# A change to a kernel

A Trainium2 kernel in Tile. Each change is traced through the code before it is run; then its result is given, and at the end why.

## The inputs

From the reference program:

~~~python
D_MODEL = 1024
BATCH = 1
SEQ = 512
DEPTH = 2
GRID_W = 64
CTX_LEN = 256
N_EVEN = (DEPTH + 1) // 2
N_ODD = DEPTH // 2
HEAD_DIM_A = 64
E_A = D_MODEL
HEADS_A = E_A // HEAD_DIM_A
E_B = D_MODEL
LORA_W = 64
LORA_A = 64
SHORT_CONV = 3
E_C = 2 * D_MODEL
CONF_CONV = 31
PROJ_EVEN = 4 * E_A + 4 * E_B
EVEN_SPLITS = [E_A, 2 * E_A, 3 * E_A, 4 * E_A, 4 * E_A + E_B, 4 * E_A + 2 * E_B, 4 * E_A + 3 * E_B]
RMS_EPS = 1e-6
LN_EPS = 1e-5
GN_EPS = 64e-5
kernel_name = "hybrid_rwkv7_shortconv_conformer_dit"
_drawn_inputs = setup_inputs
def setup_inputs(seed: int = 0) -> dict:
    key = jax.random.key(seed)
    ks = iter(jax.random.split(key, 40))
    nrm = lambda shape, s: jax.random.normal(next(ks), shape, jnp.float32) * s
    uni = lambda shape, lo, hi: jax.random.uniform(next(ks), shape, jnp.float32, lo, hi)
    D = D_MODEL
    return {
        "x": nrm((BATCH, SEQ, D), 1.0),
        "c": nrm((BATCH, D), 1.0),
        "ctx": nrm((BATCH, CTX_LEN, D), 1.0),
        "c_ctx": nrm((D,), 1.0),
        "mod_w": nrm((DEPTH, D, 3 * D), 0.5 * D ** -0.5),
        "mod_b": nrm((DEPTH, 3 * D), 0.01),
        "g_pre": 1.0 + nrm((DEPTH, D), 0.02),
        "g_post": 1.0 + nrm((DEPTH, D), 0.02),
        "ev_w_in": nrm((N_EVEN, D, PROJ_EVEN), D ** -0.5),
        "ev_w_out": nrm((N_EVEN, E_A + E_B, D), (E_A + E_B) ** -0.5),
        "ev_mu_rkv": uni((N_EVEN, 3, E_A), 0.0, 1.0),
        "ev_mu_wa": uni((N_EVEN, 2, D), 0.0, 1.0),
        "ev_w0": uni((N_EVEN, 2, E_A), -6.0, -0.5),
        "ev_w1": nrm((N_EVEN, 2, D, LORA_W), D ** -0.5),
        "ev_w2": nrm((N_EVEN, 2, LORA_W, E_A), 0.5 * LORA_W ** -0.5),
        "ev_a0": nrm((N_EVEN, 2, E_A), 0.1),
        "ev_a1": nrm((N_EVEN, 2, D, LORA_A), D ** -0.5),
        "ev_a2": nrm((N_EVEN, 2, LORA_A, E_A), 0.5 * LORA_A ** -0.5),
        "ev_k_k": 0.85 + nrm((N_EVEN, E_A), 0.05),
        "ev_k_a": 1.0 + nrm((N_EVEN, E_A), 0.05),
        "ev_r_k": nrm((N_EVEN, 2, HEADS_A, HEAD_DIM_A), 0.1),
        "ev_lnx_w": 1.0 + nrm((N_EVEN, E_A), 0.02),
        "ev_lnx_b": nrm((N_EVEN, E_A), 0.01),
        "ev_sc_w": nrm((N_EVEN, SHORT_CONV, E_B), SHORT_CONV ** -0.5),
        "od_w_in": nrm((N_ODD, D, 3 * E_C), D ** -0.5),
        "od_dw_w": nrm((N_ODD, CONF_CONV, E_C), CONF_CONV ** -0.5),
        "od_dw_b": nrm((N_ODD, E_C), 0.01),
        "od_ln_w": 1.0 + nrm((N_ODD, E_C), 0.02),
        "od_ln_b": nrm((N_ODD, E_C), 0.01),
        "od_w_out": nrm((N_ODD, E_C, D), E_C ** -0.5),
    }
def setup_inputs(seed=0):
    import zlib
    import numpy as np
    out = dict(_drawn_inputs(seed))
    spreads = {}
    factors = {'mod_b': 3.266,
     'g_pre': 3.867,
     'g_post': 6.965,
     'ev_mu_wa': 3.896,
     'ev_w1': 6.425,
     'ev_w2': 6.448,
     'ev_a0': 7.632,
     'ev_k_k': 22.088,
     'ev_k_a': 2.817,
     'ev_lnx_w': 200.0,
     'ev_lnx_b': 200.0,
     'od_dw_b': 8.0,
     'od_ln_w': 133.541,
     'od_ln_b': 200.0,
     'ctx': 3.237,
     'c_ctx': 7.036}
    for name, (base, spread) in spreads.items():
        noise = np.random.default_rng([zlib.crc32(name.encode()), seed]).standard_normal(out[name].shape)
        drawn = base * np.exp(spread * noise) if base else spread * noise
        out[name] = __import__('jax').numpy.asarray(drawn.astype(out[name].dtype))
    for name, factor in factors.items():
        out[name] = (out[name] * factor).astype(out[name].dtype)
    return out
~~~

## The kernel

This version passes the check below. Parts that the changes do not touch are left out, as marked.

~~~python
import math
from contextlib import ExitStack, nullcontext
import concourse.bass as bass
import concourse.tile as tile
from concourse import mybir
from concourse._compat import with_exitstack
F32 = mybir.dt.float32
F32R = mybir.dt.float32r
AF = mybir.ActivationFunctionType
ALU = mybir.AluOpType
PSUM = bass.MemoryType.PSUM
DRAM = bass.MemoryType.DRAM
P = 128
D = 1024
KT = 8
SEQ = 512
CTX = 256
TOK = CTX + SEQ
NPAIR = 8
CH = 64
NCTX = CTX // CH
NLAT = SEQ // CH
NCH = NCTX + NLAT
EC = 2048
NDFT = 79
NPROD = 119
LIGHT_AFTER = ((0, None, 0), (None, 1, 4))
HEAVY_AFTER = ((3, None, 3, 2), (5, None, None, None))
CONV_AFTER = (0, 2, 7, 6)
PA_ORDER = ((0, 1), (1, 0), (1, 1), (0, 0))
HEAVY = ("ANB", "ANBV")
STAGE = ("KLSMVHvF", "OPLSMHF", "OSPLMHFC")
FILL_R = (0, 0, 2, 3, 4, 4, 4, 4)
FILL_Z = (0, 1, 1, 1, 3, 3, 3, 3)
ZR = (slice(0, 64), slice(64, 128))
KAPPA = math.exp(-0.5)
RMS_EPS = 1e-6
LN_EPS = 1e-5
GN_EPS = 64e-5
COLS = ([("c", 8), ("c_ctx", 8)],
# ... lines 41 to 45 left out
def kernel_body(ctx: ExitStack, tc: tile.TileContext, I: dict, out: bass.AP):
    nc = tc.nc
    V, S, G, T = nc.vector, nc.scalar, nc.gpsimd, nc.tensor
    def mm(o, lhsT, rhs, start, stop):
        env["pe"] = T.matmul(o, lhsT, rhs, start=start, stop=stop)
        return env["pe"]
    def mm3(o, ah, al, bh, bl, start, stop, go=mm):
        go(o, ah, bh, start, False)
        go(o, ah, bl, False, False)
        go(o, al, bh, False, stop)
    cp = ctx.enter_context(tc.tile_pool(name="cp", bufs=1))
    dp = ctx.enter_context(tc.tile_pool(name="dp", bufs=1, space=DRAM))
    def const(name, shape, dt=F32):
        return cp.tile(shape, dt, tag=name, name=name)
    ident = const("ident", [P, P])
    epsr = const("epsr", [P, 4])
    G.memset(epsr[:, 0:1], RMS_EPS)
# ... lines 63 to 65 left out
    G.memset(ones, 1.0)
    nc.sync.dma_start(ident, I["ident"])
    colsrc = {
        "g_pre0": I["g_pre"][0], "mod_b0": I["mod_b"][0], "c": I["c"][0], "c_ctx": I["c_ctx"],
# ... lines 70 to 80 left out
        for nm, n in grp:
            colpos[nm] = (gi, off, n)
            off += n
    def col(nm, j, n=1):
        gi, off, _ = colpos[nm]
        return colt[gi][:, off + j : off + j + n]
# ... lines 87 to 93 left out
    ysp = dp.tile([16, P, SEQ], F32, tag="ysp", name="ysp")
    psp = dp.tile([NPAIR, 4, P, SEQ], F32, tag="psp", name="psp")
    x1d = dp.tile([4, P, D], F32, tag="x1d", name="x1d")
    h0d = dp.tile([NPAIR, P, P], F32, tag="h0d", name="h0d")
    dwd = dp.tile([NPROD, EC], F32, tag="dwd", name="dwd")
    gvd = dp.tile([2, D], F32, tag="gvd", name="gvd")
    ps = ctx.enter_context(tc.tile_pool(name="ps", bufs=1, space=PSUM))
    w_in = I["ev_w_in"][0]
    wo = I["ev_w_out"][0]
    ORDER = list(range(8, 16)) + list(range(8))
    env = {"lo": V, "first": False}
    def bank(name, tag):
        return ps.tile([P, 512], F32, tag=tag, name=name, bufs=2 if tag in ("at", "zo") else 1)
    def hilo(src, raw, hi, lo, eng=nc.sync):
        if eng:
            eng.dma_start(raw if len(src.shape) == 2 else raw.rearrange("p (k c) -> p k c", c=src.shape[2]), src)
        else:
            raw = src
        S.copy(hi, raw)
        env["lo"].tensor_tensor(out=lo, in0=raw, in1=hi, op=ALU.subtract)
        return hi, lo
    def outproj(m0, tags, ks, held, early=lambda k: (None, None, None), between={}):
        acc = [[bank(f"o{m0 + m}{n}", tags[2 * m + n]) for n in range(2)] for m in range(2)]
        for k in ks:
            y, yr, ws = early(k)
            if y is None:
                y = op.tile([P, 512], F32R, tag="y", name=f"y{m0}_{k}", bufs=4)
# ... lines 121 to 123 left out
            else:
                if yr is None:
                    yr = op.tile([P, 256], F32, tag="yr", name=f"yr{m0}_{k}", bufs=4)
                hilo(ysp[k, :, m0 * P : m0 * P + 2 * P], yr, yh, yl)
            if k not in held:
                if ws is None:
                    ws = [op.tile([P, D], F32, tag="wr", name=f"wr{m0}_{k}", bufs=3)] + [
                        op.tile([P, D], F32R, tag="w", name=f"w{x}{m0}_{k}", bufs=6) for x in "hl"]
# ... lines 132 to 139 left out
                between[k]()
        return acc
    l0, rs = ExitStack(), ExitStack()
    flip = {"mm": 0, "at": 0}
    I32 = mybir.dt.int32
    RMAGIC = float(0x5F3759DF - (1 << 22) - (1 << 31))
    def ps_mm(name):
        flip["mm"] ^= 1
        return ps.tile([P, 512], F32, tag=f"mm{flip['mm']}", name=name)
    def ps_at(name):
        return ps.tile([P, 512], F32, tag="at", name=name, bufs=2)
    cvp = l0.enter_context(tc.tile_pool(name="cvp", bufs=1, reuse_waits="tile"))
    hlp = rs.enter_context(tc.tile_pool(name="hlp", bufs=1, reuse_waits="tile", side="right"))
    wp = rs.enter_context(tc.tile_pool(name="wp", bufs=2, reuse_waits="tile", side="right"))
    wk = l0.enter_context(tc.tile_pool(name="wk", bufs=1, reuse_waits="tile"))
    NBUF = {"tmp": 3, "bon": 3, "AR": 6, "BK": 2, "BKt": 4, "UV": 2, "E": 2, "PC0": 4, "PC1": 4, "rnq": 2,
            "H": 2}
    SIZE = {"AR": D, "BK": 1536, "BKt": D, "UV": 2 * D, "O": 768, "X": D, "E": 4 * D, "P": 528, "H": 256, "HP": 256,
            "h0": 256, "PC0": 8, "PC1": 8, "rnq": 48, "xtmp": 144}
    def w(tag, name, dt=F32):
        return wk.tile([P, SIZE.get(tag, 512)], dt, tag=tag, name=name, bufs=NBUF.get(tag, 1))
    def ch3(t, x=CH):
        return t.rearrange("p (c x) -> p c x", x=x)
    def small(name, shape):
        return cvp.tile(shape, F32, tag=name, name=name)
# ... lines 165 to 168 left out
    maskE = small("maskE", [P, 3, P])
    scm = small("scm", [P, NLAT * 66])
    sg = small("sg", [P, NLAT, 66])
    cx = small("cx", [P, NLAT, 66])
    Nt = small("Nt", [P, 16, 32])
    ss6 = small("ss6", [P, 16])
    mwB = [cvp.tile([P, SEQ], F32, tag=f"{t}{z}", name=f"mwb{t}{z}") for t in ("tanhl", "xal") for z in range(2)]
    lorl = []
    class Rows:
        def __init__(self, tiles):
            self.tiles = tiles
        def __getitem__(self, key):
            p, kt, c = key
            return self.tiles[kt // 4][p, kt % 4, c]
    hlat = tuple(Rows([hlp.tile([P, 4, SEQ], F32R, tag=t + "0", name=t + "0")]) for t in ("hlh", "hll"))
    mwH = [hlp.tile([P, 4, SEQ], F32, tag=t + "1", name="mw" + t) for t in ("hlh", "hll")]
    hlp.tile([P, 8], F32, tag="pad", name="padh")
# ... lines 186 to 189 left out
    uhs = [ps.tile([P, 512], F32, tag=f"uh{i}", name=f"uh{i}") for i in range(2)]
    half = {}
    def hc(nmh, j):
        return hcol[:, half[nmh] + j : half[nmh] + j + 1]
    def start():
        def rows(gi, eng):
            rw = w(("P", "k_", "v_", "r_")[gi], f"rows{gi}")
            n_all = 0
            for nm, n in COLS[gi]:
                src = colsrc[nm]
                while len(src.shape) > 1:
                    src = src.rearrange("a b -> (a b)" if len(src.shape) == 2 else "a b c -> (a b c)")
                eng.dma_start(rw[n_all : n_all + n, 0:P], src.rearrange("(a b) -> a b", b=P))
                n_all += n
            return rw, n_all
        def turn(gi, rw, n_all):
            pt = ps_at(f"rowsT{gi}")
            T.transpose(pt[:, :n_all], rw[:n_all, 0:P], ident[:n_all, :n_all])
            V.tensor_copy(colt[gi], pt[:, :n_all])
        turn(0, *rows(0, nc.scalar))
        S.activation(s2[:, :, 0], col("c", 0, 8), AF.Silu)
        S.activation(s2[:, :, 1], col("c_ctx", 0, 8), AF.Silu)
        dft = w("xtmp", "dft")[:31, :NPROD]
        tokt = [w("AR", f"tok{j}") for j in range(6)]
        for j in range(6):
            nc.sync.dma_start(tokt[j], I["ctx"][0, j * P : (j + 1) * P, :] if j < 2 else
                              I["x"][0, (j - 2) * P : (j - 1) * P, :])
        uvt = [w("UV", f"uvt{k}") for k in range(2)]
        mws = [E1[:, D * q : D * q + D] for q in range(4)] + [w("X", "mw4"), uvt[1][:, D : 2 * D], uvt[0][:, D : 2 * D]]
        mws = [t.rearrange("p (s c) -> p s c", s=2) for t in mws]
# ... lines 220 to 229 left out
        for n in range(4):
            ns = slice(n * 512, n * 512 + 512)
            dww = w("lwh", "dww3") if n == 3 else cvp.tile([P, SEQ], F32, tag=("cg", "yb", "gz")[n], name=f"dww{n}")
            nc.gpsimd.dma_start(dww[:31], I["od_dw_w"][0, :, ns])
            pw = ps_mm(f"pwh{n}") if n % 2 else uhs[n // 2]
            mm(pw[:NPROD], dft, dww[:31], True, True)
            wh = w(("kk", "kd", "a", "lwl")[n], f"wh{n}")
            with tc.issue_after(sq_.ins):
# ... lines 238 to 241 left out
        def mod_half(a, homes):
            mp = ps.tile([P, 512], F32, tag="zo", name=f"mp{a}", bufs=2)
            V.memset(mp, 0.0)
            mps = []
            for i in range(4):
                for kt in (2 * i, 2 * i + 1):
                    env["last"] = nc.sync.dma_start(mws[homes[kt]], mods[kt * P : (kt + 1) * P, :, a])
                go = pinned()
                for q in (2, 3, 0, 1):
                    kt = 2 * i + q // 2
                    with tc.high_priority() if q != 2 else nullcontext():
                        mp_ = go(mp[32 * q : 32 * q + 2, :], s2[:, kt, :], mws[homes[kt]][:, q % 2], i == 0, i == 3)
                mps.append(mp_.ins)
            return mp, mps
        def mod_cols(a, mp):
# ... lines 257 to 259 left out
            mt = ps.tile([P, 512], F32, tag="zo", name=f"mt{a}", bufs=2)
# ... lines 261 to 272 left out
        def turned(a, mps):
            for kt in range(4 * a, 4 * a + 4):
                for i, (j0, nj, o0) in enumerate(((0, 2, 1), (2, 4, 259))):
                    pt = ps_mm(f"xt{kt}{i}") if kt % 2 else uhs[i]
                    with tc.issue_after(mps[kt // 2]):
                        for j in range(nj):
                            T.transpose(pt[:, j * P : (j + 1) * P], tokt[j0 + j][:, kt * P : (kt + 1) * P], ident)
                    (V.tensor_copy if i else S.copy)(hp[kt][:, o0 : o0 + nj * P], pt[:, : nj * P])
        def made(a):
            for kt in range(4 * a, 4 * a + 4):
                for (z, n, d0) in ((1, CTX, 1), (0, SEQ, 259)):
                    hv = hp[kt][:, d0 : d0 + n]
                    dh_, dl_ = (hch, hcl) if z else hlat
                    S.activation(dh_[:, kt, :], hv, AF.Identity, scale=gsc0[:, kt, z : z + 1], bias=modc0[:, kt, z : z + 1])
                    if z == 0 and kt % 2:
                        S.activation(hv, hv, AF.Identity, scale=gsc0[:, kt, z : z + 1], bias=modc0[:, kt, z : z + 1])
                    else:
                        V.tensor_scalar(out=hv, in0=hv, scalar1=gsc0[:, kt, z : z + 1],
                                        scalar2=modc0[:, kt, z : z + 1], op0=ALU.mult, op1=ALU.add)
                    V.tensor_tensor(out=dl_[:, kt, :], in0=hv, in1=dh_[:, kt, :], op=ALU.subtract)
# ... lines 293 to 308 left out
        for h, t in zip(hlat, ("hlh", "hll")):
            h.tiles.append(hlp.tile([P, 4, SEQ], F32R, tag=t + "1", name=t + "1"))
        made(1)
        first_w["spectra"] = whs, mps[-1]
        V.tensor_scalar(out=omu, in0=col("mu_rkv", 0, 24), scalar1=-1.0, scalar2=1.0, op0=ALU.mult, op1=ALU.add)
        V.tensor_scalar(out=hmu, in0=col("mu_rkv", 0, 24), scalar1=0.5, scalar2=None, op0=ALU.mult)
        V.tensor_scalar(out=owa, in0=col("mu_wa", 0, 16), scalar1=-1.0, scalar2=1.0, op0=ALU.mult, op1=ALU.add)
        V.tensor_scalar(out=hwa, in0=col("mu_wa", 0, 16), scalar1=0.5, scalar2=None, op0=ALU.mult)
        V.tensor_scalar(out=hka, in0=col("k_a", 0, 8), scalar1=0.5, scalar2=None, op0=ALU.mult)
        V.tensor_scalar(out=oka, in0=hka, scalar1=-1.0, scalar2=1.0, op0=ALU.mult, op1=ALU.add)
# ... lines 319 to 337 left out
    def lora(hp, w1, between):
        pwl, pal = (ps.tile([P, 512], F32, tag="zo", name=n, bufs=2) for n in ("pwl", "pal"))
# ... lines 340 to 354 left out
        lorl.extend([cvp.tile([P, SEQ], F32R, tag=f"{t}{z}", name=f"{t}{z}") for z in range(2)] for t in ("tanhl", "xal"))
# ... lines 356 to 365 left out
    def lo_for(nm):
        env["lo"] = V
    def w_half(src, name):
        raw = wp.tile([P, 512], F32, tag="wr", name="wr" + name, bufs=2)
        hi, lo = (wp.tile([P, 512], F32R, tag="w" + x, name=f"w{x}{name}", bufs=3) for x in "hl")
        with tc.high_priority() if env["first"] else nullcontext():
            return hilo(src, raw, hi, lo)
    def early_w(cb, raw):
        res = []
        for b in range(2):
            t = w("AR", f"wk1{b}", F32R)
            src = w_in[512 * b : 512 * b + 512, cb * P : (cb + 1) * P].rearrange("(k p) c -> p k c", p=P)
            res.append(hilo(src, raw[:, 512 * b : 512 * b + 512], t[:, 0:512], t[:, 512:1024]))
        return res
    def load_w(cb, name):
        lo_for(name)
        src = w_in[:, cb * P : (cb + 1) * P].rearrange("(k p) c -> p k c", p=P)
        return [w_half(src[:, 4 * b : 4 * b + 4, :], f"{name}{b}") for b in range(2)]
    def proj(wt, o, h):
        for kt in range(KT):
            ks = slice(kt % 4 * P, kt % 4 * P + P)
            wh, wl = wt[kt // 4]
            mm3(o, wh[:, ks], wl[:, ks], h[0][:, kt, :], h[1][:, kt, :], kt == 0, kt == KT - 1)
    def shifted(pl, res, p, which):
        j, n = which * 8 + p, pl.shape[1]
        S.activation(res, pl, AF.Copy, scale=omu[:, j : j + 1])
        V.scalar_tensor_tensor(out=res[:, 1:n], in0=pl[:, 0 : n - 1], scalar=hmu[:, j : j + 1],
                               in1=res[:, 1:n], op0=ALU.mult, op1=ALU.add)
        V.scalar_tensor_tensor(out=res[:, 0 : n - 1], in0=pl[:, 1:n], scalar=hmu[:, j : j + 1],
                               in1=res[:, 0 : n - 1], op0=ALU.mult, op1=ALU.add)
    def project(p, which, rc=None, between=None):
        nm = "rkv"[which] + str(p)
# ... lines 398 to 408 left out
        rl = cvp.tile([P, SEQ], F32, tag=tag, name="l" + nm)
        shifted(pl, rl, p, which)
        nc.gpsimd.dma_start(psp[p, which], rl)
    def state(lat, x):
        ps_ = [x] if lat else [2 * x, 2 * x + 1]
        m = SEQ // len(ps_)
        return {"lat": lat, "nm": ("l" if lat else "c") + str(x), "p": x,
                "parts": [(p, slice(j * m, (j + 1) * m)) for j, p in enumerate(ps_)]}
    def prep_ctx(b, between=None, st=None, kinds=(1, 2), inner=None, js=(0, 1)):
        st = st or state(False, b)
        for which in kinds:
            nm = "rkv"[which]
            if nm not in st:
                st[nm] = w("r_" if which == 1 and b % 2 else nm + "_", nm + st["nm"])
            for p, cs in [st["parts"][j] for j in js]:
                project(p, which, st[nm][:, cs], inner)
                if between:
                    between()
        return st
    def prep_lat(p):
        st = state(True, p)
        st["H"] = w("h0", f"h0_{p}")[:, 0:P].rearrange("p (z x) -> p z x", z=2)
        for which in (1, 2, 0):
            t = w("rkv"[which] + "_", "rkv"[which] + st["nm"])
            nc.gpsimd.dma_start(t, psp[p, which])
            st["rkv"[which]] = t
        nc.gpsimd.dma_start(st["H"], h0d[p].rearrange("p (z x) -> p z x", z=2))
        return st
    def anchored(st, i):
        es = ExitStack()
        if st is not None and i is not None:
            for x in st["anc"][min(i, len(st["anc"]) - 1)]:
                es.enter_context(tc.issue_after(x))
        return es
    def rsqrt(y, hx, u):
        V.tensor_scalar(out=y.bitcast(I32), in0=hx.bitcast(I32), scalar1=-0.5, scalar2=RMAGIC, op0=ALU.mult, op1=ALU.add)
        for _ in range(3):
            V.tensor_tensor(out=u, in0=y, in1=y, op=ALU.mult)
            V.tensor_tensor(out=u, in0=u, in1=hx, op=ALU.mult)
            V.scalar_tensor_tensor(out=y, in0=u, scalar=1.5, in1=y, op0=ALU.subtract, op1=ALU.mult)
    def light(st, an=None, mid=None):
        la = LIGHT_AFTER[an is not None and an["lat"]]
        with anchored(an, la[0]):
            light0(st)
        for z in range(2):
            with anchored(an, la[z + 1]):
                lightz(st, z)
            if z == 0 and mid:
                mid()
    def light0(st):
        lat, nm, parts = st["lat"], st["nm"], st["parts"]
# ... lines 460 to 477 left out
        def low_(i, z, name):
            pl = ps_at(name)
            if lat:
                mm(pl, lwh[:, i, z, :], lorl[i][z], True, False)
                mm(pl, lwl[:, i, z, :], lorl[i][z], False, True)
            else:
                rows = slice(64 * z, 64 * z + 64)
                for lw, (_, cs) in zip(lws, parts):
                    mm(pl[:, cs], lw[rows, i, :], lorc[i][rows, :], True, True)
            return pl
        sq = w("tmp", "sq" + nm)
        for p, cs in parts:
# ... lines 490 to 496 left out
        V.tensor_scalar(out=hx, in0=ct.rearrange("p (a b) -> p a b", b=32)[:, :, 0], scalar1=1e-24, scalar2=0.5,
                        op0=ALU.max, op1=ALU.mult)
# ... lines 499 to 502 left out
        for p, cs in parts:
# ... lines 504 to 509 left out
    bufs = {}
    def buf(tag, st, z=0):
        key = (tag, st["lat"], st["p"] % 2, z)
        if key not in bufs:
            if tag == "E" and not st["lat"]:
                t = E1[:, st["p"] % 2 * 2 * D : st["p"] % 2 * 2 * D + 2 * D]
            else:
                t = w(tag, "%s%d%d%d" % key)
            bufs[key] = t.rearrange("p (h q x) -> p h q x", h=2, q=16) if tag == "E" else ch3(t, P)
        return bufs[key]
    def lightz(st, z):
        lat, nm, parts, low, kk = (st[x] for x in ("lat", "nm", "parts", "low", "kk"))
# ... lines 522 to 524 left out
        for p, cs in parts:
# ... lines 526 to 531 left out
        for p, cs in parts:
# ... lines 533 to 539 left out
        S.activation(cumf, cumf, AF.Exp, scale=-0.5 * KAPPA)
        PC = w(f"PC{z}", f"PC{nm}{z}")
# ... lines 542 to 544 left out
        for p, cs in parts:
            S.activation(kd[:, cs], a[:, cs], AF.Identity, scale=hka[:, p : p + 1], bias=oka[:, p : p + 1])
        V.tensor_tensor(out=kd, in0=kd, in1=k_, op=ALU.mult)
# ... lines 548 to 555 left out
        V.scalar_tensor_tensor(out=a, in0=a, scalar=1.0, in1=kk, op0=ALU.add, op1=ALU.mult)
        AR = ch3(w("AR", f"AR{nm}{z}"), P)
        BK = ch3(w("BK", f"BK{nm}{z}"), 3 * CH)
# ... lines 559 to 565 left out
        else:
            V.scalar_tensor_tensor(out=AR[:, :, 0:CH], in0=kka, scalar=-1.0, in1=Pr[:, :, 0:CH],
                                   op0=ALU.mult, op1=ALU.mult)
            Pi = Pr[:, :, 1:65]
            V.tensor_tensor(out=AR[:, :, CH:], in0=ch3(r_), in1=Pi[:, :, ::-1] if z else Pi, op=ALU.mult)
        V.scalar_tensor_tensor(out=BK[:, :, ZR[1]], in0=ba, scalar=0.5, in1=iPr, op0=ALU.mult, op1=ALU.mult)
        V.tensor_tensor(out=BK[:, :, ZR[0]], in0=kdc, in1=iPr[:, :, ::-1] if z else iPr, op=ALU.mult)
        S.copy(BK[ZR[1], :, P:], BK[ZR[1], :, ZR[0]])
        st["AR"].append(AR)
        st["BK"].append(BK)
    def pinned(behind=()):
        prev = []
        def go(o, lhsT, rhs, start=True, stop=True, op=mm):
            e = op(o, lhsT, rhs, start, stop)
            if not prev:
                for x in behind:
                    tc.add_manual_dep(e.ins, x.ins.name,
                                      mybir.DependencyInfo(mybir.DependencyClass.Sync, mybir.DependencyReason.DATA),
                                      reason="both banks free")
            if prev:
                tc.add_manual_dep(e.ins, prev[-1].name,
                                  mybir.DependencyInfo(mybir.DependencyClass.NoSync, mybir.DependencyReason.DATA),
                                  reason="written order")
            prev[:] = [e.ins]
            return e
        return go
    def tr(o, a, idn, start, stop):
        return T.transpose(o, a, idn)
    def kb(BK, h, c):
        return BK[ZR[h], c, h * CH : h * CH + P]
    def heavy(st, an=None):
        ha = (None,) * 4 if an is None else HEAVY_AFTER[an["lat"]]
        lat, nm = st["lat"], st["nm"]
        UV = buf("UV", st)
        E = buf("E", st)
        st["UV"], st["E"], st["BKt"] = UV, E, [buf("BKt", st, z) for z in range(2)]
        def pa():
            for gi, (z, g) in enumerate(PA_ORDER if lat else ((0, 0), (1, 0))):
                with anchored(an, ha[gi if lat else 2 * gi]):
                    AR, BK = st["AR"][z], st["BK"][z]
                    m, x = (4, P) if lat else (8, CH)
                    c0 = m * g
                    pas = [ch3(ps_at(f"pa{nm}{z}{g}{h}"), x) for h in range(2)]
                    go = pinned(st["ev"] if lat else ())
                    st["ev"] = []
                    for c in range(m):
                        for h in (1, 0):
                            go(pas[h][:, c, :], kb(BK, h, c0 + c), AR[ZR[h], c0 + c, 0:x])
                    for h in range(2):
                        st["ev"].append(V.tensor_tensor(
                            out=E[:, h, z * NLAT + c0 : z * NLAT + c0 + m, :], in0=pas[h],
                            in1=maskE[:, z * (1 + h) : z * (1 + h) + 1, 0:x].to_broadcast([P, m, x]), op=ALU.mult))
        def pb():
            for z in range(2):
                pbs = [ch3(ps_at(f"pb{nm}{z}{h}")) for h in range(2)]
                go = pinned(st["ev"] if lat else ())
                st["ev"] = []
                for c in range(NLAT):
                    for h in (1, 0):
                        go(pbs[h][:, c, :], kb(st["BK"][z], h, c), ident[ZR[h], ZR[h]], op=tr)
                for h in range(2):
                    st["ev"].append(S.copy(st["BKt"][z][:, :, ZR[h]], pbs[h]))
        def nt():
            for h in range(2):
                for b in range(2):
                    rs = slice(64 * (1 - h) + 32 * b, 64 * (1 - h) + 32 * b + 32)
                    S.copy(Nt[rs], E[rs, h, :, 32 * b : 32 * b + 32])
        def pv():
            pv, v_ = ch3(ps_at(f"pv{nm}")), st["v"]
            for c in range(NLAT):
                for h in range(2):
                    mm(pv[ZR[h], c, :], v_[ZR[h], c * CH : (c + 1) * CH], ctr[ZR[h], ZR[h]], True, True)
            for z in range(2):
                for h in range(2):
                    src = pv[ZR[h]].rearrange("p (j c) x -> p j c x", j=2)
                    dst = UV[ZR[h], z * NLAT : (z + 1) * NLAT, ZR[h]].rearrange("p (j c) x -> p j c x", j=2)
                    S.copy(dst, src if lat or not z else src[:, :, ::-1, :])
        def po():
            if lat:
                bon = st["bon"]
                pb = ps_at("pbon" + nm)
                mm(pb, blk, bon, True, True)
                V.scalar_tensor_tensor(out=bon, in0=pb, scalar=0.5, in1=st["v"], op0=ALU.mult, op1=ALU.mult)
        st["po"], st["pv"] = po, pv
        for x in HEAVY[lat]:
            {"A": pa, "B": pb, "N": nt, "V": pv, "O": po}[x]()
    def solve(st):
        nm, E = st["nm"], st["E"]
        Xt = w("X", "X" + nm)
        X = Xt.rearrange("p (a b) -> p a b", b=32)
        Yt = w("Y", "Y" + nm)
        Y = Yt.rearrange("p (a b) -> p a b", b=16)
# ... lines 658 to 669 left out
    def merge(st):
        nm, E, Y = st["nm"], st["E"], st["Y"]
# ... lines 672 to 675 left out
            for b in range(2):
                rs = slice(64 * z + 32 * b, 64 * z + 32 * b + 32)
                (V.tensor_copy if b else S.copy)(E[rs, 1 - z, :, 32 * b : 32 * b + 32], R1[rs])
        pg = px = uhs[1]
        top = [slice(64 * z, 64 * z + 32) for z in range(2)]
        low = [slice(64 * z + 32, 64 * z + 64) for z in range(2)]
        for q in range(16):
            for z in range(2):
                mm(pg[low[z], q * 32 : q * 32 + 32], E[top[z], 1 - z, q, 32:64], R2[top[z], q, :],
                   True, True)
        for z in range(2):
            (V.tensor_copy if z else S.copy)(Gs[low[z]], ch3(pg[low[z]], 32))
        for q in range(16):
            for z in range(2):
                mm(px[top[z], q * 32 : q * 32 + 32], Gs[low[z], q, :], R1[low[z], q, :], True, True)
        for z in range(2):
            (V.tensor_copy if z else S.copy)(E[top[z], 1 - z, :, 32:64], ch3(px[top[z]], 32))
    cmm = pinned()
    def chain_ctx(st, i):
        UV, E, BKt, AR, PC = (st[x] for x in ("UV", "E", "BKt", "AR", "PC"))
        nm, b, uh, H = st["nm"], st["p"], uhs[0], st.get("H")
        def four(t):
            return t[:, 0:256].rearrange("p (k x) -> p k x", x=CH)
        Hn = four(w("H", f"H{nm}_{i}"))
        st["H"] = Hn
        zo = ps.tile([P, 512], F32, tag="zo", name=f"zo{nm}_{i}", bufs=2)
        kzh = [(2 * z + j, z, 4 * j + (3 - i if z else i), h) for j in range(2) for z in range(2) for h in range(2)]
        zz, uz, u4 = four(zo), four(zo[:, 256:512]), four(uh)
        if i:
            for k, z, c, h in kzh[::-1]:
                cmm(zz[ZR[1 - h], k, :], AR[z][ZR[h], c, 0:CH], H[ZR[h], k, :], k == 3, False)
        for k, z, c, h in kzh:
            e_ = cmm(zz[ZR[1 - h], k, :], E[ZR[h], h, z * NLAT + c, :], UV[ZR[h], 4 * k + i, ZR[h]],
                     not i and k == 0, k == 3)
        Zs = four(cx.rearrange("p c x -> p (c x)"))
        S.copy(Zs, zz)
        for k, z, c, h in kzh:
            cmm(uz[ZR[1 - h], k, :], E[ZR[1 - h], h, z * NLAT + c, :], Zs[ZR[1 - h], k, :])
        for h in range(2):
            u_ = S.copy(UV[ZR[1 - h], i::4, ZR[h]], uz[ZR[1 - h]])
        for k, z, c, h in kzh[::-1]:
            cmm(u4[ZR[h], k, :], BKt[z][:, c, ZR[h]], UV[:, 4 * k + i, ZR[h]])
        def pc(k, i):
            return PC[k // 2][:, 4 * (1 - k % 2 if k // 2 else k % 2) + i :][:, 0:1]
        for k in range(4):
            if i == 0:
                h_ = V.tensor_scalar(out=Hn[:, k, :], in0=u4[:, k, :], scalar1=pc(k, i), scalar2=None, op0=ALU.mult)
            else:
                h_ = V.scalar_tensor_tensor(out=Hn[:, k, :], in0=u4[:, k, :], scalar=pc(k, i),
                                            in1=st["HP"][:, k, :], op0=ALU.mult, op1=ALU.add)
        st.setdefault("anc", []).append([e_.ins, u_.ins, h_.ins])
        if i == NCTX - 1:
            for j in range(2):
                nc.sync.dma_start(h0d[2 * b + j].rearrange("p (z x) -> p z x", z=2), Hn[:, j::2, :])
        else:
            st["HP"] = four(w("HP", f"HP{nm}_{i}"))
            for k in range(4):
                S.activation(st["HP"][:, k, :], Hn[:, k, :], AF.Copy, scale=pc(k, i + 1))
    def scale_H(st, H, i):
        t = w("HP", f"HP{st['nm']}_{i}")[:, 0:P].rearrange("p (z x) -> p z x", z=2)
        for z in range(2):
            S.activation(t[:, z, :], H[:, z, :], AF.Copy, scale=st["PC"][z][:, i : i + 1])
        return t
    def chain_lat(st, i):
        nm, p = st["nm"], st["p"]
        UV, E, BKt, AR, PC = st["UV"], st["E"], st["BKt"], st["AR"], st["PC"]
        uh, nch = ch3(uhs[0]), NLAT
        if i == 0:
            st["HP"] = scale_H(st, st["H"], 0)
            st["O"] = ch3(w("O", f"O{nm}"))
        H, HP = st["H"], st["HP"]
        cs = (i, nch - 1 - i)
        O = st["O"]
        zo = ps.tile([P, 4, CH], F32, tag="zo", name=f"zo{nm}_{i}", bufs=2)
        hz = [(h, z) for z in range(2) for h in range(2)]
        oc = (2, 3) if i < nch // 2 else (3, 2)
        for h, z in hz[::-1]:
            m0_ = cmm(zo[ZR[1 - h], z, :], AR[z][ZR[h], cs[z], 0:CH], H[ZR[h], z, :], z == 1, False)
        st.setdefault("anchor", []).append(m0_.ins)
        for h, z in hz:
            cmm(zo[ZR[1 - h], z, :], E[ZR[h], h, z * nch + cs[z], 0:CH], UV[ZR[h], z * nch + cs[z], ZR[h]],
                False, z == 1)
        Zs = O[:, 8 + 2 * (i % 2) : 10 + 2 * (i % 2), :]
        S.copy(Zs, zo[:, 0:2, :])
        for h, z in hz:
            cmm(uh[ZR[1 - h], z, :], E[ZR[1 - h], h, z * nch + cs[z], 0:CH], Zs[ZR[1 - h], z, :])
        for h, z in hz:
            cmm(zo[ZR[1 - h], oc[z], :], AR[z][ZR[h], cs[z], CH:], H[ZR[h], z, :], z == 0, False)
        for h in range(2):
            u_ = S.copy(UV[ZR[1 - h], i : 2 * nch - i : 2 * nch - 1 - 2 * i, ZR[h]], uh[ZR[1 - h], 0:2, :])
        h_ = None
        if i < nch - 1:
            for h, z in hz[::-1]:
                cmm(uh[ZR[h], 2 + z, :], BKt[z][:, cs[z], ZR[h]], UV[:, z * nch + cs[z], ZR[h]])
            Hn = w("H", f"H{nm}_{i}")[:, 0:P].rearrange("p (z x) -> p z x", z=2)
            for z in range(2):
                h_ = V.scalar_tensor_tensor(out=Hn[:, z, :], in0=uh[:, 2 + z, :],
                                            scalar=PC[z][:, i : i + 1], in1=HP[:, z, :], op0=ALU.mult, op1=ALU.add)
            st["H"] = Hn
            if i < nch - 2:
                st["HP"] = scale_H(st, Hn, i + 1)
        st.setdefault("anc", []).append([x.ins for x in (m0_, u_, h_) if x is not None])
        for h, z in hz:
            cmm(zo[ZR[1 - h], oc[z], :], E[:, h, z * nch + cs[z], CH:], UV[:, z * nch + cs[z], ZR[h]],
                False, z == 1)
        if i < nch // 2:
            S.copy(O[:, i : nch - i : nch - 1 - 2 * i, :], zo[:, 2:4, :])
        else:
            o = O[:, nch - 1 - i : i + 1 : 2 * i + 1 - nch, :]
            V.tensor_tensor(out=o, in0=zo[:, 2:4, :], in1=o, op=ALU.add)
    def gate(p, cb, nm):
        wt = load_w(cb + p, f"{nm}{p}")
        pz = ps_mm(f"p{nm}{p}")
        proj(wt, pz, hlat)
        g = cvp.tile([P, SEQ], F32, tag="gz", name=f"g{nm}{p}")
        S.activation(g, pz, AF.Tanh, scale=0.5)
        V.scalar_tensor_tensor(out=g, in0=g, scalar=1.0, in1=pz, op0=ALU.add, op1=ALU.mult)
        return g
    def finish(st):
        p, Osb = st["p"], st["O"]
        O3 = Osb[:, 0:8, :]
        sq = w("tmp", f"osq{p}")
        rw = wk.tile([P, 32], F32, tag="orq", name=f"orq{p}")
        S.activation(ch3(sq), O3, AF.Square)
        V.tensor_reduce(rw[:, 0:8], ch3(sq), mybir.AxisListType.X, ALU.add)
        V.tensor_scalar(out=rw[:, 0:8], in0=rw[:, 0:8], scalar1=0.5 / CH, scalar2=0.5 * GN_EPS, op0=ALU.mult, op1=ALU.add)
        rsqrt(rw[:, 8:16], rw[:, 0:8], rw[:, 16:24])
        V.tensor_tensor(out=O3, in0=O3, in1=rw[:, 8:16].unsqueeze(2).to_broadcast([P, 8, CH]), op=ALU.mult)
        po = ps.tile([P, 512], F32, tag="zo", name=f"po{p}", bufs=2)
        go = pinned()
        for c in range(NLAT):
            for h in range(2):
                go(po[ZR[h], c * CH : (c + 1) * CH], O3[ZR[1 - h], c, :], ident[ZR[1 - h], ZR[1 - h]])
        gz = w("tmp", f"gz{p}")
        nc.gpsimd.dma_start(gz, psp[p, 3])
        oT = st["bon"]
        V.scalar_tensor_tensor(out=oT, in0=po, scalar=hc("lnx_w", p), in1=oT, op0=ALU.mult, op1=ALU.add)
        V.scalar_tensor_tensor(out=oT, in0=oT, scalar=hc("lnx_b", p), in1=gz, op0=ALU.add, op1=ALU.mult)
        nc.gpsimd.dma_start(ysp[p], oT)
    def fill(p):
        project(p, 0)
        gz = gate(p, 24, "za")
        nc.gpsimd.dma_start(psp[p, 3], gz)
    def after(anchor):
        return tc.issue_after(anchor) if anchor is not None else nullcontext()
    def conv_branch(p, an=None):
        anchors = [None if an is None or x is None else an[x] for x in ((0, 2, 4, 6) if p == 7 else CONV_AFTER)]
# ... lines 823 to 826 left out
        cg = cvp.tile([P, SEQ], F32, tag="cg", name=f"cg{p}")
        S.copy(cg, pcg)
        with after(anchors[1]):
            wt = load_w(48 + p, f"xb{p}")
            pxb = ps_mm(f"pxb{p}")
            proj(wt, pxb, hlat)
        V.tensor_tensor(out=cx[:, :, 1:65], in0=ch3(pxb), in1=ch3(cg), op=ALU.mult)
        yb = cvp.tile([P, SEQ], F32, tag="yb", name=f"yb{p}")
        S.activation(ch3(yb), cx[:, :, 0:64], AF.Copy, scale=hc("sc_w", p))
        for j in (1, 2):
            V.scalar_tensor_tensor(out=ch3(yb), in0=cx[:, :, j : j + 64], scalar=hc("sc_w", 8 * j + p),
                                   in1=ch3(yb), op0=ALU.mult, op1=ALU.add)
        with after(anchors[2]):
            wt = load_w(32 + p, f"bg{p}")
            pbg = ps_mm(f"pbg{p}")
            proj(wt, pbg, hlat)
        V.tensor_tensor(out=yb, in0=pbg, in1=yb, op=ALU.mult)
        with after(anchors[3]):
            gz = gate(p, 56, "zb")
        V.tensor_tensor(out=yb, in0=yb, in1=gz, op=ALU.mult)
# ... lines 847 to 855 left out
    def home(g, q):
        if g % 2:
            return mws[q]
        return mwB[q] if g < 8 else E1[:, 2 * D + 512 * q : 2 * D + 512 * q + 512]
    def rest():
        n = mv["n"]
        mv["n"] += 1
        if n:
            g = n - 1
            half_, kt = g // 8, g % 8
            if kt == 0:
                mv["acc"] = uhs[0] if half_ == 0 else ps.tile([P, 512], F32, tag="zo", name="mpb", bufs=2)
                V.memset(mv["acc"], 0.0)
            go = pinned()
            qs = (3, 2, 1, 0) if g % 2 else (0, 1, 2, 3)
            with tc.issue_after(env["pe"].ins):
                for q in qs:
                    with tc.high_priority() if q != qs[0] else nullcontext():
                        go(mv["acc"][32 * q : 32 * q + 2, :], s2[:, kt, :], home(g, q), kt == 0, kt == KT - 1)
            if kt == KT - 1:
                rested(half_, mv["acc"])
# ... lines 877 to 886 left out
    def rested(half_, acc):
        row = w("HP", f"mrow{half_}")
        mt = ps_at(f"mr{half_}")
        for b in range(2):
            S.copy(row, acc[:, 256 * b : 256 * b + 256])
            for j in range(2):
                T.transpose(mt[:, (2 * b + j) * P : (2 * b + j + 1) * P], row[:, j * P : (j + 1) * P], ident)
        src = mt.rearrange("p (j q x) -> p q j x", j=4, q=4)[:, :, :, 0]
        for dst, u0, n, bias in (((gate0, 0, 2, col("mod_b0", 16, 8)), (modc1[:, 0:8], 2, 2, col("mod_b1", 0, 8)))
# ... lines 896 to 900 left out
    def fills(x):
        for p in range(8):
            if FILL_R[p] == x:
                project(p, 0)
            if FILL_Z[p] == x:
                gz = gate(p, 24, "za")
                nc.gpsimd.dma_start(psp[p, 3], gz)
    sts = [prep_ctx(0, rest)]
    whs, behind = first_w["spectra"]
    with tc.issue_after(behind):
        for ns, wh in whs:
            d_ = nc.gpsimd.dma_start(dwd[0 : NPROD - 1, ns], wh[: NPROD - 1])
            tc.add_manual_dep(d_.ins, behind.name,
# ... lines 914 to 917 left out
    env["first"] = True
    light(sts[0], mid=lambda: sts.append(prep_ctx(1, rest, kinds=(1,), inner=rest, js=(0,))))
    prep_ctx(1, rest, st=sts[1], kinds=(1,), inner=rest, js=(1,))
    heavy(sts[0])
    sts[0]["pv"]()
    solve(sts[0])
    prep_ctx(1, rest, st=sts[1], kinds=(2,), inner=rest)
# ... lines 925 to 930 left out
    for s in range(12):
        st = sts[s]
# ... lines 933 to 942 left out
        for x in STAGE[(s >= 2) + (s >= 4)]:
# ... lines 944 to 966 left out
            elif x == "C":
                conv_branch(s - 3, st["anchor"])
                if s == 10:
                    rs.close()
                    op = rs.enter_context(tc.tile_pool(name="op", bufs=1, reuse_waits="tile", side="right"))
# ... lines 972 to 1007 left out
    op.tile([P, 8], F32, tag="pad", name="pado")
    l0.close()
    with ExitStack() as l1:
        lp = l1.enter_context(tc.tile_pool(name="lp", bufs=1, reuse_waits="tile"))
        BUFS = {"wz": 4, "wa": 10, "wb": 10, "pt": 2, "xr": 8, "a": 4, "pr": 4, "raw": 3}
        def lt(tag, name, dt=F32):
            return (lq if tag in ("xr", "pr") else lp).tile([P, 512 if tag in ("a", "pr") else D], dt, tag=tag, name=name,
                                                            bufs=BUFS[tag])
        def split(src, name, tag):
            raw = lt("raw", name + "r")
            return hilo(src, raw, *(lt(tag, name + x, F32R) for x in "hl"))
        def big(name, shape, dt=F32):
            return lp.tile(shape, dt, tag=name, name=name)
        def dense(name):
            flip["mm"] = (flip["mm"] + 1) % 4
            return bank(name, ("mm0", "mm1", "uh0", "uh1")[flip["mm"]])
        def rstd(ssq, eps):
            r_ = S.activation(ssq[:, 2:3], ssq[:, 2:3], AF.Sqrt, bias=epsr[:, eps : eps + 1], scale=1.0 / D)
            V.reciprocal(ssq[:, 3:4], ssq[:, 2:3])
            return r_
        def gate_rows(layer):
            g = lq.tile([P, D], F32, tag="gg", name="gg1") if layer else lt("wz", "gg0")
            nc.gpsimd.dma_start(g, gvd[layer].unsqueeze(0).to_broadcast([P, D]))
            return g
        def post(m, pss, gg):
            xr = lt("wz", f"x{m}")
            nc.gpsimd.dma_start(xr, I["x"][0, m * P : (m + 1) * P, :])
            ssq = lp.tile([P, 4], F32, tag="ssq", name=f"ssqa{m}", bufs=4)
            t = lp.tile([P, D], F32, tag="pt", name=f"pta{m}", bufs=2)
# ... lines 1037 to 1047 left out
        def norm(m, x1):
            ssq = lp.tile([P, 4], F32, tag="ssq", name=f"ssqb{m}", bufs=4)
            xn = lp.tile([P, D], F32, tag="pt", name=f"xn{m}", bufs=2)
# ... lines 1051 to 1079 left out
        V.tensor_tensor(out=dfl, in0=dfw, in1=dfh, op=ALU.subtract)
        nc.gpsimd.dma_start(dbe, I["dbe"])
        nc.gpsimd.dma_start(dinv, I["dinv"])
        def rows(m):
            norm(m, post(m, acc0[m], gg))
# ... lines 1085 to 1092 left out
            def forward():
                px = [bank(f"px{n}{m}{s}", "zo") for s in range(2)]
                for s in range(2):
                    tp(px[s][:NPROD], dfh, ahl[s], True, False)
                for s in range(2):
                    tp(px[s][:NPROD], dfl, ahl[s], False, True)
                for s in range(2):
                    V.scalar_tensor_tensor(out=pr[s][:NPROD], in0=px[s][:NPROD], scalar=dbe[:, 0:1],
                                           in1=What[:, n * 512 : n * 512 + 512], op0=ALU.add, op1=ALU.mult)
            def back():
                pc = bank(f"pc{n}{m}", "at")
                for b in range(2):
                    bs = slice(256 * b, 256 * b + 256)
                    for s in range(2):
                        tp(pc[64 * s : 64 * s + 64, bs], dinv, pr[s][:NPROD, bs])
                cr = cres[m][n // 2][:, (n % 2) * 512 : (n % 2) * 512 + 512]
                S.copy(cr, pc)
                V.bn_stats(stats[:, m, n, :], cr)
# ... lines 1111 to 1114 left out
        def weights(n):
            for part, tag in ((1, "wa"), (0, "wb")):
                for kt in range(0, KT, 2):
                    c0 = part * EC + n * 512
                    src = w1_in[kt * P : (kt + 2) * P, c0 : c0 + 512].rearrange("(a p) c -> p a c", p=P)
                    w = split(src, f"wc{n}{part}{kt}", tag)
                    for q in range(2):
                        ws[part, kt + q] = [t[:, q * 512 : q * 512 + 512] for t in w]
        def products(n, m):
            ms = slice(m * P, (m + 1) * P)
            pp = []
            for part in (1, 0):
                pu = dense(f"pu{n}{m}{part}")
                for kt in range(KT):
                    wh, wl = ws[part, kt]
                    mm3(pu, h1h[:, kt, ms], h1l[:, kt, ms], wh, wl, kt == 0, kt == KT - 1, mm if n + m < 2 else tp)
                pp.append(pu)
                if late:
                    late.pop(0)()
            return pp
        def gated(n, m, pp):
            a = lt("a", f"a{n}{m}")
            S.activation(a, pp[0], AF.Sigmoid)
            V.tensor_tensor(out=a, in0=pp[1], in1=a, op=ALU.mult)
            ah = lt("wz", f"ah{n}{m}", F32R)
            ahl = [ah[:, 512 * s : 512 * s + 512] for s in range(2)]
            for s in range(2):
                hr, lr = slice(64 * s, 64 * s + 64), slice(64 - 64 * s, 128 - 64 * s)
                S.copy(ahl[s][hr], a[hr])
                V.tensor_tensor(out=ahl[s][lr], in0=a[hr], in1=ahl[s][hr], op=ALU.subtract)
            return ahl
# ... lines 1146 to 1154 left out
        lq = rs.enter_context(tc.tile_pool(name="lq", bufs=1, reuse_waits="tile", side="right"))
        What = lq.tile([NPROD, EC], F32, tag="What", name="What")
# ... lines 1157 to 1167 left out
        for m in range(4):
            mv = lp.tile([P, 4], F32, tag="mv", name=f"mv{m}", bufs=2)
# ... lines 1170 to 1204 left out
        lq.tile([P, 8], F32, tag="pad", name="padq")
# ... lines 1206 to 1208 left out
        ssqs = [lp.tile([P, 4], F32, tag="ssq", name=f"ssqc{m}", bufs=4) for m in range(4)]
        svs = [lp.tile([P, 2, 512], F32, tag="pt", name=f"sv{q}", bufs=2) for q in range(2)]
        KEEP = 4
        for n in range(2):
            sl = slice(n * 512, n * 512 + 512)
            acc = [dense(f"f{n}{m}") if n == 0 else bank(f"f{n}{m}", ("at", "zo")[m // 2]) for m in range(4)]
            wf = {}
            def go(j, m):
                yh, yl = ys[j]
                ms = slice(m * P, (m + 1) * P)
                wh, wl = (t[:, (j % 2) * 512 : (j % 2) * 512 + 512] for t in wf[j // 2])
                mm3(acc[m], yh[:, ms], yl[:, ms], wh, wl, j == 0, j == 15)
# ... lines 1221 to 1247 left out
def _consts():
    import numpy as np
    f = np.float32
    ident = np.eye(P, dtype=f)
# ... lines 1252 to 1257 left out
    for h in range(2):
        k, b = (slice(64 * x, 64 * x + 64) for x in (h, 1 - h))
        m[:, h, 0, :64] = np.tile(i < j, (2, 1))
        m[:, h, 0, 64:] = np.tile(i <= j, (2, 1))
# ... lines 1262 to 1295 left out
_INS = ["x", "c", "ctx", "c_ctx", "mod_w", "mod_b", "g_pre", "g_post", "ev_w_in", "ev_w_out", "ev_mu_rkv",
        "ev_mu_wa", "ev_w0", "ev_w1", "ev_w2", "ev_a0", "ev_a1", "ev_a2", "ev_k_k", "ev_k_a", "ev_r_k",
        "ev_lnx_w", "ev_lnx_b", "ev_sc_w", "od_w_in", "od_dw_w", "od_dw_b", "od_ln_w", "od_ln_b", "od_w_out"]
def kernel(**inputs):
# ... lines 1300 to 1308 left out
    for name, a in every.items():
        a = _np.ascontiguousarray(a)
        arrays[f"in_{name}_dram"] = a
        aps[name] = nc.dram_tensor(f"in_{name}_dram", a.shape, _mybir.dt.from_np(a.dtype), kind="ExternalInput").ap()
    out = nc.dram_tensor("out_0_dram", (1, SEQ, D), F32, kind="ExternalOutput").ap()
# ... lines 1314 to 1318 left out
~~~

## The check

Each version is built for the chip and then run in the instruction-level simulator with its race detector on. The run must end, and the outputs must be finite and agree with the reference within bounds. A version can fail by a data race, a semaphore race, a deadlock, NaN or inf, wrong values, a read of memory that it has not written, or a refusal by the build. The simulator fills memory that was never written with NaN and refuses most reads of bytes that still belong to an earlier tile. Tile gives a tile its slot at its first write; tiles of one tag take their slots in the order in which the code first writes them, while other ready work may be reordered; a deadlock over slots is found when the kernel is built.

## Change 1, to the kernel above

~~~diff
--- before.py
+++ after.py
@@ -698,19 +698,28 @@
             return t[:, 0:256].rearrange("p (k x) -> p k x", x=CH)
         Hn = four(w("H", f"H{nm}_{i}"))
         st["H"] = Hn
-        zo = ps.tile([P, 512], F32, tag="zo", name=f"zo{nm}_{i}", bufs=2)
-        kzh = [(2 * z + j, z, 4 * j + (3 - i if z else i), h) for j in range(2) for z in range(2) for h in range(2)]
+        def at(i):
+            return [(2 * z + j, z, 4 * j + (3 - i if z else i), h) for j in range(2) for z in range(2) for h in range(2)]
+        def values(i):
+            st["zo"] = zo = ps.tile([P, 512], F32, tag="zo", name=f"zo{nm}_{i}", bufs=2)
+            return [(lambda k=k, z=z, c=c, h=h: cmm(four(zo)[ZR[1 - h], k, :], E[ZR[h], h, z * NLAT + c, :],
+                                                    UV[ZR[h], 4 * k + i, ZR[h]], k == 0, not i and k == 3))
+                    for k, z, c, h in at(i)]
+        if i == 0:
+            for go in values(0):
+                e_ = go()
+        zo, kzh = st["zo"], at(i)
         zz, uz, u4 = four(zo), four(zo[:, 256:512]), four(uh)
         if i:
             for k, z, c, h in kzh[::-1]:
-                cmm(zz[ZR[1 - h], k, :], AR[z][ZR[h], c, 0:CH], H[ZR[h], k, :], k == 3, False)
-        for k, z, c, h in kzh:
-            e_ = cmm(zz[ZR[1 - h], k, :], E[ZR[h], h, z * NLAT + c, :], UV[ZR[h], 4 * k + i, ZR[h]],
-                     not i and k == 0, k == 3)
+                e_ = cmm(zz[ZR[1 - h], k, :], AR[z][ZR[h], c, 0:CH], H[ZR[h], k, :], False, k == 0)
         Zs = four(cx.rearrange("p c x -> p (c x)"))
         S.copy(Zs, zz)
+        ahead = values(i + 1) if i < NCTX - 1 else []
         for k, z, c, h in kzh:
             cmm(uz[ZR[1 - h], k, :], E[ZR[1 - h], h, z * NLAT + c, :], Zs[ZR[1 - h], k, :])
+            if ahead:
+                ahead.pop(0)()
         for h in range(2):
             u_ = S.copy(UV[ZR[1 - h], i::4, ZR[h]], uz[ZR[1 - h]])
         for k, z, c, h in kzh[::-1]:
@@ -746,21 +755,29 @@
         H, HP = st["H"], st["HP"]
         cs = (i, nch - 1 - i)
         O = st["O"]
-        zo = ps.tile([P, 4, CH], F32, tag="zo", name=f"zo{nm}_{i}", bufs=2)
         hz = [(h, z) for z in range(2) for h in range(2)]
         oc = (2, 3) if i < nch // 2 else (3, 2)
-        for h, z in hz[::-1]:
-            m0_ = cmm(zo[ZR[1 - h], z, :], AR[z][ZR[h], cs[z], 0:CH], H[ZR[h], z, :], z == 1, False)
+        def values(i):
+            st["zo"] = zo = ps.tile([P, 4, CH], F32, tag="zo", name=f"zo{nm}_{i}", bufs=2)
+            cs = (i, nch - 1 - i)
+            return [(lambda h=h, z=z: cmm(zo[ZR[1 - h], z, :], E[ZR[h], h, z * nch + cs[z], 0:CH],
+                                          UV[ZR[h], z * nch + cs[z], ZR[h]], z == 0, False)) for h, z in hz]
+        if i == 0:
+            for go in values(0):
+                go()
+        zo = st["zo"]
+        for z in (1, 0):
+            for h in range(2):
+                m0_ = cmm(zo[ZR[1 - h], z, :], AR[z][ZR[h], cs[z], 0:CH], H[ZR[h], z, :], False, z == 0)
+                cmm(zo[ZR[1 - h], oc[z], :], AR[z][ZR[1 - h], cs[z], CH:], H[ZR[1 - h], z, :], False, False)
         st.setdefault("anchor", []).append(m0_.ins)
-        for h, z in hz:
-            cmm(zo[ZR[1 - h], z, :], E[ZR[h], h, z * nch + cs[z], 0:CH], UV[ZR[h], z * nch + cs[z], ZR[h]],
-                False, z == 1)
         Zs = O[:, 8 + 2 * (i % 2) : 10 + 2 * (i % 2), :]
         S.copy(Zs, zo[:, 0:2, :])
+        ahead = values(i + 1) if i < nch - 1 else []
         for h, z in hz:
             cmm(uh[ZR[1 - h], z, :], E[ZR[1 - h], h, z * nch + cs[z], 0:CH], Zs[ZR[1 - h], z, :])
-        for h, z in hz:
-            cmm(zo[ZR[1 - h], oc[z], :], AR[z][ZR[h], cs[z], CH:], H[ZR[h], z, :], z == 0, False)
+            if ahead:
+                ahead.pop(0)()
         for h in range(2):
             u_ = S.copy(UV[ZR[1 - h], i : 2 * nch - i : 2 * nch - 1 - 2 * i, ZR[h]], uh[ZR[1 - h], 0:2, :])
         h_ = None
@@ -776,8 +793,7 @@
                 st["HP"] = scale_H(st, Hn, i + 1)
         st.setdefault("anc", []).append([x.ins for x in (m0_, u_, h_) if x is not None])
         for h, z in hz:
-            cmm(zo[ZR[1 - h], oc[z], :], E[:, h, z * nch + cs[z], CH:], UV[:, z * nch + cs[z], ZR[h]],
-                False, z == 1)
+            cmm(zo[ZR[h], oc[z], :], E[:, h, z * nch + cs[z], CH:], UV[:, z * nch + cs[z], ZR[h]], False, z == 1)
         if i < nch // 2:
             S.copy(O[:, i : nch - i : nch - 1 - 2 * i, :], zo[:, 2:4, :])
         else:
@@ -805,7 +821,7 @@
         go = pinned()
         for c in range(NLAT):
             for h in range(2):
-                go(po[ZR[h], c * CH : (c + 1) * CH], O3[ZR[1 - h], c, :], ident[ZR[1 - h], ZR[1 - h]])
+                go(po[ZR[h], c * CH : (c + 1) * CH], O3[ZR[h], c, :], ident[ZR[h], ZR[h]])
         gz = w("tmp", f"gz{p}")
         nc.gpsimd.dma_start(gz, psp[p, 3])
         oT = st["bon"]
~~~

### Trace

1. The hunks in order.
- Hunk 1, `chain_ctx`: the `E`×`UV` matmuls into `zz` move into `values(i)`, which allocates the "zo" tile (PSUM, bufs=2) and carries `start` on `k == 0`. The `AR`×`H` matmuls follow with `start` False. `values(i + 1)` is interleaved with the `uz` matmuls of step i.
- Hunk 2, `chain_lat`: the same move with `start` on `z == 0`. The `oc[z]` matmuls move up beside `m0_`, read `AR[z][ZR[1 - h], …]` and `H[ZR[1 - h], …]`, and lose their `start`.
- Hunk 3: the last `oc[z]` matmuls write `zo[ZR[h]]` instead of `zo[ZR[1 - h]]`.
- Hunk 4, `finish`: `O3` and `ident` are read at `ZR[h]`.

2. Written-bits in `chain_ctx`. The Trainium skill, "PSUM — Partial Sum Buffer", states that a first matmul clears the bits of the whole bank on the quadrants it writes, and that a later matmul overwrites where the bit is clear and adds where it is set.
- `at(i)` gives k in the order 0,0,2,2,1,1,3,3, with h = 0,1 inside each pair.
- k=0, h=0 writes partitions 64–127 with `start`; k=0, h=1 writes 0–63 with `start`. Columns of k = 2, 1, 3 are then clear and are overwritten.
- For i = 1..3 the `AR`×`H` group adds onto columns 0–255, whose bits are set. Nothing else writes that tile in between, since the `uz` matmuls of step i−1 target the other tile.
- The `uz` matmuls carry `start=True` and clear this bank's bits after `S.copy(Zs, zz)` has taken the sum; each is a single product.
The sum in `zz` is the same two terms in swapped order.

3. Are the operands of `values(i + 1)` ready early? In `chain_ctx` it reads `UV[ZR[h], 4 * k + i + 1, ZR[h]]`, the diagonal blocks written by `S.copy(dst, …)` in `pv`. The step's own write, `S.copy(UV[ZR[1 - h], i::4, ZR[h]], …)`, goes to off-diagonal blocks. In `chain_lat` likewise: read `UV[ZR[h], …, ZR[h]]`, write `UV[ZR[1 - h], …, ZR[h]]`. `E` is final before step 0, which already reads it. The moved reads need nothing that step i produces.

4. Written-bits in `chain_lat`. `hz` is (0,0),(1,0),(0,1),(1,1). The z=0 pair starts both halves, columns 0–63; the z=1 pair overwrites 64–127. `m0_` adds onto both. The `oc[z]` matmuls hit columns 128–255, still clear, and overwrite: i=0 has oc=(2,3), i=4 and i=7 have (3,2), one write per half and column block. The final group adds onto set bits, with no `start` on this tile in between; the `uh` starts are in `uhs[0]`.

5. The flip of halves. The moved matmul with loop h writes `zo[ZR[1 - h], oc[z]]` from head `1 - h`, so head g lands on `ZR[g]`. Hunk 3 puts head h on `ZR[h]`, and hunk 4 reads `O3[ZR[h]]` into `po[ZR[h]]`. The normalisation in `finish` is per partition and chunk. The three places agree.

6. Slots of "zo". During step i the tiles zo_i and zo_{i+1} are both live, which is 2 of 2.
- zo_{i+1} is first written after `S.copy(Zs, …)` of step i and needs the slot of zo_{i-1}. That tile's last readers are the `u_` copies (context) or the copy/add into `O` (latent) of step i−1, written earlier in the code.
- Last trips: `i < NCTX - 1` and `i < nch - 1` leave `ahead` empty at i=3 and i=7, so no tile is left open.
- `po` in `finish` and `mpb` in `rest` share the tag. The position of `po` against the chain steps is in the left-out body of the `s` loop and is not decided here.

7. Neighbours on TensorE. The Trainium skill, "PSUM — Partial Sum Buffer", states that different row tiles cannot write one bank at the same time, that software must separate them, and that on one bank and quadrant this was measured to raise a collision error. The Trainium skill, "TensorE: Matmul & The Clock Gate", states that the row tile follows the operands' start partition, and that matmuls on distinct row groups start about 4 ns apart and overlap; program order fixes start and end order only. `cmm` adds only NoSync edges, "written order".
- Before the change: `hz[::-1]` gives (rows, output) = (64, 0), (0, 64), (64, 0), (0, 64); the `E` group continues (0, 64), (64, 0). Every change of row tile between neighbours also changes the output partitions.
- After the change, `values(0)` ends on h=1: rows 64–127, output 0–63.
- z=1, h=0: `m0_` has rows `ZR[0]`, output `zo[ZR[1], 1]`. The next matmul has rows `ZR[1]` (`AR[z][ZR[1 - h]]`, `H[ZR[1 - h]]`) and output `zo[ZR[1], 3]`.
- These two are adjacent, use row tiles 0 and 64, and write partitions 64–127 of one bank: `zo` is [P, 4, 64] fp32, 1024 bytes, a single tile. Columns 64–127 and 192–255 are disjoint.
- z=1, h=1: rows 64 to output 0–63, column block 1, then rows 0 to output 0–63, block 3. The same pairing repeats for z=0.
Is anything between them? Both read `AR[z]` and `H[:, z, :]`. A semaphore wait on the second for an operand does not make it await the first's completion, and the code adds no Sync edge between the two. Two row tiles write the same bank and quadrants with queue order alone, four times per step, from i=0 of the first latent chain.

8. The remaining new neighbours.
- `chain_ctx`: `values` ends k=3, h=1 (rows 64, output 0), and the reversed `AR` group begins with the same rows and output.
- Interleaved groups: `uz` with rows `ZR[1 - h]` and output `ZR[1 - h]` in zo_i, then `values` with rows `ZR[h]` in zo_{i+1}, a different live tile and so a different bank. In `chain_lat` the partner is `uhs[0]`. Within each bank a change of rows goes with a change of output half.
- Hunk 3 uses all 128 rows. `finish` alternates (0, 0), (64, 64), disjoint quadrants.
All new operands are SBUF inputs and PSUM outputs at start partitions 0 or 64, with shapes as before.

9. Weighing. The written bits, operand readiness and the head layout hold (steps 2–5). A slot deadlock on "zo" would be found at build and so come first, but it depends on left-out lines and the printed ones show none. A fault the printed lines do show is step 7: back-to-back matmuls from different row tiles into one bank and the same quadrants of `zo` in `chain_lat`, present in the instruction stream on every schedule because `cmm` pins their order. The forecast is a PSUM bank conflict at the first latent chain step.

Verdict before the run: it fails with a data race (chance of passing: 22 in 100).

### Result

The version failed with a data race.

~~~text
PsumBankConflict: PSUM bank conflict (core 0): PE WRITE(zol0_0_5357) and the earlier PE WRITE(zol0_0_5357) both use PSUM bank 7, partitions 64-95, and nothing orders them: the earlier instruction is PE instruction #2508 and engine PE is only synchronized with PE instructions through #2463. PSUM collision: two Tensor Engine matmuls from different row tiles (stationary operands at SBUF partitions 0 and 64, tiling mode 64x64) write the same PSUM bank quadrant (partitions 64-127 and 64-127) without ordering. The PE array runs different row tiles of one tiling mode concurrently; on trn2 this is NRT error 1004 (PSUM_COLLISION) at 4 or more fp32 columns per matmul and silently wrong sums at 1-2 columns.
Prior Instruction I-5362 :  PE Matmult wait:S[DMASW3_49]>=224 out=[dt.float32@zol0_0_5357_set+16448:[[256, 64], [1, 64]]] in=[dt.float32@h0_0_3913_set+64:[[256, 64], [1, 64]], dt.float32@ARl01_4005_set+896:[[1024, 64], [1, 64]]] start_tensor_calc=False stop_tensor_calc=False tile_size=(64, 64) tile_position=(0, 64) 
Current Instruction I-5363 :  PE Matmult out=[dt.float32@zol0_0_5357_set+16576:[[256, 64], [1, 64]]] in=[dt.float32@h0_0_3913_set+16448:[[256, 64], [1, 64]], dt.float32@ARl01_4005_set+66496:[[1024, 64], [1, 64]]] start_tensor_calc=False stop_tensor_calc=False tile_size=(64, 64) tile_position=(64, 64) 
~~~

## Trying a fix

Step 7 found this: I-5362 and I-5363 are `m0_` and the moved `oc[z]` matmul, row tiles 0 and 64, in `zol0_0_5357`, partitions 64-127. The repair needs a completion wait between them; `Zs` supplies one, so `oc[z]` goes after the `uh` matmuls, with the flipped halves kept.

~~~diff
--- before.py
+++ after.py
@@ -770,5 +770,4 @@
             for h in range(2):
                 m0_ = cmm(zo[ZR[1 - h], z, :], AR[z][ZR[h], cs[z], 0:CH], H[ZR[h], z, :], False, z == 0)
-                cmm(zo[ZR[1 - h], oc[z], :], AR[z][ZR[1 - h], cs[z], CH:], H[ZR[1 - h], z, :], False, False)
         st.setdefault("anchor", []).append(m0_.ins)
         Zs = O[:, 8 + 2 * (i % 2) : 10 + 2 * (i % 2), :]
@@ -779,4 +778,6 @@
             if ahead:
                 ahead.pop(0)()
+        for h, z in hz:
+            cmm(zo[ZR[h], oc[z], :], AR[z][ZR[h], cs[z], CH:], H[ZR[h], z, :], z == 0, False)
         for h in range(2):
             u_ = S.copy(UV[ZR[1 - h], i : 2 * nch - i : 2 * nch - 1 - 2 * i, ZR[h]], uh[ZR[1 - h], 0:2, :])
~~~

`S.copy(Zs, …)` waits for the last `m0_`, and the `uh` matmuls wait for that copy, so the later `oc[z]` writes are ordered after every other row tile's write to the bank. Their `z == 0` start clears only bits of sums already copied. Head h still lands on `ZR[h]`, matching `finish`. The remaining risks are the "zo" slots against left-out lines and a fault in later stages that this early stop hid. Chance of passing: 84 in 100.

The patched version passed the check.

The run confirms that the pair no longer conflicts and that the outputs agree with the reference; the patched version was not run on a chip. The patch cures the fault: completion waits through `Zs` stand between the two row tiles. It gives up the early place of the `oc[z]` matmuls beside `m0_`, and restores their `z == 0` start. The early `values(i + 1)` and the flipped halves stay. For the row-tile conflict alone, a completion wait was not the only possible cure: with the old pairing of rows `ZR[h]` and half `ZR[1 - h]`, the `oc[z]` matmuls would share the row tile of `m0_` in each half.

## Why change 1 failed

The rule comes from the message and the PSUM skill page cited in step 7: different row tiles of one tiling mode must not write one bank quadrant unsynchronised. Before the change the `oc[z]` matmuls read rows `ZR[h]` and wrote half `ZR[1 - h]`, as `m0_` did, so each half of `zo` had one 64-row tile in these groups. A chip would be harmed: at 64 columns the message and that page give error 1004 where the writes overlap in time.

The trace in hindsight. Step 7 decided it, and its count of four adjacent pairs per step agrees with the code. One point of step 8 is wrong, without effect on the verdict: in `chain_ctx` the last `values` matmul and the first of the `AR` group are never neighbours on TensorE, since i=0 has no `AR` group and for later steps the `u4` matmuls of the previous step lie between them.

Step 6 left the place of `po` to left-out lines; the version built and ran, so no slot deadlock on "zo" arose. The patched version keeps the early operand reads of step 3 and the flipped halves of step 5, and its outputs agreed with the reference in the simulator, as they did with the `chain_ctx` order of step 2. Step 4's `oc[z]` writes without `start` were not run to a result, since the patched version gives that group a `start` at `z == 0`. The trace named no second fault.

To carry over. When matmuls that use only part of the rows are reordered or their operand rows are swapped, list each one's operand start partition, output partitions and PSUM tile. Writes from two row tiles of one tiling mode need different banks, different quadrants of one bank, or, after the earlier write, a wait for its completion or an explicit drain; an issue-order edge is neither.
